# A change to a kernel

A Trainium2 kernel in raw Bass. Each change is traced through the code before it is run; then its result is given, and at the end why.

## The inputs

From the reference program:

~~~python
D_MODEL = 1024
BATCH = 1
SEQ = 256
DEPTH = 1
DEC_BATCH = 1
DEC_SEQ = 64
PAST_LEN = 512
CHUNK = 64
Q_BLOCK = 128
FOX_HD = 64
FOX_HEADS = (D_MODEL // 2) // FOX_HD
FOX_W = FOX_HEADS * FOX_HD
DIFF_HD = 64
DIFF_HEADS = (D_MODEL // 2) // (2 * DIFF_HD)
DIFF_W = DIFF_HEADS * 2 * DIFF_HD
MIX_WIDTH = FOX_W + DIFF_W
OFF_FQ = 0
OFF_FK = OFF_FQ + FOX_W
OFF_FV = OFF_FK + FOX_W
OFF_FF = OFF_FV + FOX_W
OFF_DQ = OFF_FF + FOX_HEADS
OFF_DK = OFF_DQ + DIFF_W
OFF_DV = OFF_DK + DIFF_W
IN_COLS = OFF_DV + DIFF_W
NUM_BUCKETS = 32
MAX_DISTANCE = 128
N_EXPERTS = 32
TOP_K = 4
D_FF = D_MODEL
SWIGLU_LIMIT = 7.0
SWIGLU_ALPHA = 1.702
PLE_DIM = 256
NORM_EPS = 1e-6
SUBLN_EPS = 1e-5
NEG_INF = -1e30
FORGET_BIAS_INIT = 2.0
kernel_name = "fox_diff_hybrid_moe_stream_step"
_drawn_inputs = setup_inputs
def setup_inputs(seed: int = 0) -> dict:
    key = jax.random.key(seed)
    ks = iter(jax.random.split(key, 40))
    f32 = jnp.float32
    def nrm(shape, scale=1.0):
        return jax.random.normal(next(ks), shape, f32) * scale
    inp = {}
    inp["x_prompt"] = nrm((BATCH, SEQ, D_MODEL))
    inp["x_sample"] = nrm((DEC_BATCH, DEC_SEQ, D_MODEL))
    inp["p_prompt"] = nrm((DEPTH, BATCH, SEQ, PLE_DIM))
    inp["p_sample"] = nrm((DEPTH, DEC_BATCH, DEC_SEQ, PLE_DIM))
    inp["cache_fox_k"] = nrm((DEPTH, DEC_BATCH, PAST_LEN, FOX_HEADS, FOX_HD))
    inp["cache_fox_v"] = nrm((DEPTH, DEC_BATCH, PAST_LEN, FOX_HEADS, FOX_HD))
    inp["cache_fox_logf"] = jax.nn.log_sigmoid(FORGET_BIAS_INIT + nrm((DEPTH, DEC_BATCH, PAST_LEN, FOX_HEADS)))
    inp["cache_diff_k"] = nrm((DEPTH, DEC_BATCH, PAST_LEN, DIFF_HEADS, 2, DIFF_HD))
    inp["cache_diff_v"] = nrm((DEPTH, DEC_BATCH, PAST_LEN, DIFF_HEADS, 2 * DIFF_HD))
    inp["g_mix"] = 1.0 + nrm((DEPTH, D_MODEL), 0.02)
    inp["w_in"] = nrm((DEPTH, D_MODEL, IN_COLS), D_MODEL ** -0.5)
    inp["b_forget"] = FORGET_BIAS_INIT + nrm((DEPTH, FOX_HEADS), 0.1)
    inp["diff_lambda"] = nrm((DEPTH, 4, DIFF_HD), 0.1)
    inp["diff_subln_g"] = 1.0 + nrm((DEPTH, 2 * DIFF_HD), 0.02)
    inp["rel_bias_table"] = nrm((NUM_BUCKETS, DIFF_HEADS), 0.1)
    inp["w_o"] = nrm((DEPTH, MIX_WIDTH, D_MODEL), MIX_WIDTH ** -0.5)
    inp["g_ffn"] = 1.0 + nrm((DEPTH, D_MODEL), 0.02)
    inp["w_router"] = nrm((DEPTH, D_MODEL, N_EXPERTS), D_MODEL ** -0.5)
    inp["b_router"] = nrm((DEPTH, N_EXPERTS), 0.01)
    inp["w_gate"] = nrm((DEPTH, N_EXPERTS, D_MODEL, D_FF), D_MODEL ** -0.5)
    inp["b_gate"] = nrm((DEPTH, N_EXPERTS, D_FF), 0.01)
    inp["w_up"] = nrm((DEPTH, N_EXPERTS, D_MODEL, D_FF), D_MODEL ** -0.5)
    inp["b_up"] = nrm((DEPTH, N_EXPERTS, D_FF), 0.01)
    inp["w_down"] = nrm((DEPTH, N_EXPERTS, D_FF, D_MODEL), D_FF ** -0.5)
    inp["b_down"] = nrm((DEPTH, N_EXPERTS, D_MODEL), 0.01)
    inp["g_ple"] = 1.0 + nrm((DEPTH, D_MODEL), 0.02)
    inp["w_ple_gate"] = nrm((DEPTH, D_MODEL, D_MODEL), D_MODEL ** -0.5)
    inp["w_ple_proj"] = nrm((DEPTH, PLE_DIM, D_MODEL), PLE_DIM ** -0.5)
    inp["g_final"] = 1.0 + nrm((D_MODEL,), 0.02)
    return inp
def setup_inputs(seed=0):
    import zlib
    import numpy as np
    out = dict(_drawn_inputs(seed))
    spreads = {}
    factors = {'b_gate': 8.0, 'b_up': 8.0, 'b_down': 8.0, 'g_ple': 44.966, 'g_final': 7.454}
    for name, (base, spread) in spreads.items():
        noise = np.random.default_rng([zlib.crc32(name.encode()), seed]).standard_normal(out[name].shape)
        drawn = base * np.exp(spread * noise) if base else spread * noise
        out[name] = jnp.asarray(drawn.astype(out[name].dtype))
    for name, factor in factors.items():
        out[name] = (out[name] * factor).astype(out[name].dtype)
    return out
~~~

## The kernel

This version passes the check below. Parts that the changes do not touch are left out, as marked.

~~~python
from contextlib import ExitStack
import itertools
import math
import numpy as np
import concourse.bass as bass
from concourse import mybir
F32 = mybir.dt.float32
BF16 = mybir.dt.bfloat16
I32 = mybir.dt.int32
U32 = mybir.dt.uint32
ALU = mybir.AluOpType
ACT = mybir.ActivationFunctionType
AXX = mybir.AxisListType.X
P = 128
D = 1024
DC = D // P
SEQ, DEC, PAST = 256, 64, 512
NTOK = SEQ + DEC
ROWS = [128, 128, 64]
COL = [64, 192, 0]
NT = 3
FH, HD = 8, 64
DH = 4
GW = 512
CHUNK = 64
OFF_FF = 3 * GW
# ... lines 27 to 41 left out
RIDERS = tuple(d + k + 1 for k, d in enumerate(DOUBLES))
# ... lines 43 to 49 left out
SC = [(0, 128), (128, 384), (384, 960)]
# ... lines 51 to 67 left out
def build(nc, A, O):
    ctx = ExitStack()
    with ctx:
# ... lines 71 to 74 left out
        ps = ctx.enter_context(nc.psum_tensor("ps", [P, 8, 512], F32))
        psf = ps[:, :, :].rearrange("p b n -> p (b n)")
        ring = sb("ring", [P, RING, DC * 512])
        early = sb("early", [P, 2, DC * 512])
        X = sb("X", [P, NT, D])
        H = sb("H", [P, NT, D])
        hT = sb("hT", [P, DC, NTOK])
        area = sb("area", [P, 9216])
        def piece(slot):
            return ring[:, slot, :].rearrange("p (c n) -> p c n", c=DC)
# ... lines 85 to 96 left out
        S = ring[:, 1, 0:4 * SW].rearrange("p (b n) -> p b n", b=4)
# ... lines 98 to 106 left out
        tokT = cut(GW).rearrange("p (c n s) -> p c n s", c=QC, n=2)
        actT = cut(GW).rearrange("p (c n s) -> p c n s", c=QC, n=2)
        tok_rows, gate, sig, up, act, yrow = [cut(GW) for _ in range(6)]
# ... lines 110 to 134 left out
        tokT_2 = cut(GW).rearrange("p (c n s) -> p c n s", c=QC, n=2)
# ... lines 136 to 148 left out
        wff = sb("wff", [P, DC, FH])
        wr = sb("wr", [P, DC, NE])
        br = sb("br", [P, NE])
        bf = sb("bf", [P, FH])
        subg = sb("subg", [P, P])
# ... lines 154 to 157 left out
        tabT = sb("tabT", [DH, NB])
        ss = sb("ss", [P, 4, NT])
        half = sb("half", [P, 12])
        ssd = sb("ssd", [P, NT, DH])
# ... lines 162 to 164 left out
        cc = sb("cc", [P, DH, NT])
# ... lines 166 to 180 left out
        bvec = ring[0:DH, 2, 3072:3840]
        zvec = ring[0:DH, 1, 0:768]
# ... lines 183 to 185 left out
        wout = [piece(3), piece(4)]
        wple = early[:, :, :].rearrange("p b n -> p (b n)").rearrange("p (c n) -> p c n", c=DC)
# ... lines 188 to 194 left out
        yscr = nc.dram_tensor("expert_rows", [NTOK * TOPK * 2, GW], F32, kind="Internal").ap()
        cscr = nc.dram_tensor("running_logs", [FH, KEYS], F32, kind="Internal").ap()
        rvec = nc.dram_tensor("rel_vector", [DH, 768], F32, kind="Internal").ap()
        rscr = nc.dram_tensor("rel_by_distance", [DH, P, 769], F32, kind="Internal").ap()
# ... lines 199 to 208 left out
        hT_ps, hT_sb = sem("hT_ps"), sem("hT_sb")
# ... lines 210 to 213 left out
        kr_ps, kr_sb = sem("kr_ps"), sem("kr_sb")
        s_ps, s_sb, exp_ok, prob_ok = sem("s_ps"), sem("s_sb"), sem("exp_ok"), sem("prob_ok")
        pt_ps, pt_sb, o_ps, o_sb = sem("pt_ps"), sem("pt_sb"), sem("o_ps"), sem("o_sb")
        sub_ss, sub_rstd, mixed_ok = sem("sub_ss"), sem("sub_rstd"), sem("mixed_ok")
# ... lines 218 to 236 left out
        OFF = {(1, "q"): OFF_D, (1, "k"): OFF_D + GW, (1, "v"): OFF_D + 2 * GW, (0, "q"): 0, (0, "k"): GW, (0, "v"): 2 * GW}
# ... lines 238 to 249 left out
        CHUNKS = [i for i, (x, kind, m) in enumerate(PRODUCTS) if kind != "v"]
# ... lines 251 to 254 left out
        def chunk(k):
            o = (k % CHUNK_SLOTS) * DC * P
            return chunks[:, o:o + DC * P].rearrange("p (c n) -> p c n", c=DC)
# ... lines 258 to 265 left out
        UNITS = [(1, u // 2, u % 2) for u in range(8)] + [(0, h // 2, h % 2) for h in range(8)]
        OUTS = [(2 * i, 2 * i + 1) for i in range(DH)] + [(8 + h,) for h in range(FH)]
        OUT_OF = {u: i for i, us in enumerate(OUTS) for u in us}
        NU, NO = len(UNITS), len(OUTS)
        PAIRS = NU // 2
        def outs_of(p):
            return [i for i, us in enumerate(OUTS) if 0 <= p < PAIRS and us[0] // 2 == p]
# ... lines 273 to 287 left out
        def _(sp):
            sp.dma_start(X[:, 0:2, :], A["x_prompt"][0].rearrange("(t p) n -> p t n", p=P)).then_inc(x_in, 16)
            sp.dma_start(X[0:DEC, 2, :], A["x_sample"][0]).then_inc(x_in, 16)
            for x, n in enumerate(("cache_fox_k", "cache_diff_k")):
# ... lines 292 to 298 left out
            def load_values(x):
                sp.dma_start(wv, w_in[:, :, OFF[x, "v"]:OFF[x, "v"] + GW]).then_inc(wv_in, 16)
            for k in range(4):
                load_chunk(k)
            load_values(1)
            for k in range(4, CHUNK_SLOTS):
                load_chunk(k)
            for x, n in enumerate(("cache_fox_v", "cache_diff_v")):
                sp.dma_start(vcache[x], A[n].rearrange(RE[n], p=P)).then_inc(vc_in, 16)
            def load(e, s, into=None, done=None):
                src = wexp[s // 2][bass.ds(e, 1), s % 2].rearrange("a p c n -> (a p) c n") if not isinstance(e, int) else wexp[s // 2][e, s % 2]
                sp.dma_start((ring if into is None else into)[:, s, :].rearrange("p (c n) -> p c n", c=QC), src).then_inc((done or wst)[s], 16)
            def wait_used(i, s):
                sp.wait_ge(piece_used, lin(i, PPI, s + 1))
            def load_logs(h):
                if h >= 2:
                    sp.wait_ge(s_sb, 2 * DH + h - 1)
                sp.dma_start(logs[:, h % 2, :], cscr[h:h + 1, :].to_broadcast([P, KEYS])).then_inc(logs_in[h % 2], 16)
            sp.wait_ge(ct_sb, 1)
            sp.dma_start(cscr[:, :], CT).then_inc(logs_out, 16)
            sp.wait_ge(logs_out, 16)
            load_logs(0)
            load_logs(1)
            sp.wait_ge(u_ps, EARLY)
            load_values(0)
            for k in range(CHUNK_SLOTS, len(CHUNKS)):
                sp.wait_ge(u_ps, CHUNKS[k - CHUNK_SLOTS] + 1)
                load_chunk(k)
            for h in range(2, FH):
                load_logs(h)
# ... lines 329 to 335 stand in the diff
            sp.wait_ge(out_dma, OUT_PRE)
            load(0, 0)
            sp.wait_ge(mixed_ok, 1)
            sp.wait_ge(o_ps, NO)
            for s in (1, 2, 5):
                load(0, s)
            sp.wait_ge(wo_ps, 2 * NT)
            for s in (3, 4):
                load(0, s)
            for s in range(2):
                load(1, s, early, ahead)
            for s in range(2):
                wait_used(FIRST, s)
                load(2, s)
            for s in range(2, PPI):
                wait_used(FIRST, s)
                load(1, s)
            sp.wait_ge(items_ok, 1)
            def loaded(i):
                return sp.value_load(loadtab[0:1, bass.ds(lin(i, 1), 1)], min_val=0, max_val=NE - 1)
            def load_around(i, between=None):
                e = loaded(item(i, 1))
                for s in range(2, PPI):
                    if s == 4 and between is not None:
                        sp.dma_start(wple[:, between * 4:between * 4 + 4, :],
                                     w_gate_rows[:, between * 4:between * 4 + 4, :]).then_inc(tail_in[0], 16)
                    wait_used(i, s)
                    load(e, s)
                e = loaded(item(i, 2))
                for s in range(2):
# ... lines 366 to 398 left out
            sp.dma_start(O["y_prompt"][0].rearrange("(t p) n -> p t n", p=P), H[:, 0:2, :]).then_inc(y_out, 16)
            sp.wait_ge(rows_ok, 4 * NT)
            sp.dma_start(O["y_sample"][0], H[0:DEC, 2, :]).then_inc(y_out, 16)
            sp.wait_ge(y_out, 32)
        @block.gpsimd
        def _(pool):
# ... lines 405 to 425 left out
            def power(tile, width, scale, eps, src_sem, src_n, dst_sem):
                pool.wait_ge(src_sem, src_n)
                link(g.tensor_scalar(tile, tile, scale, eps, ALU.mult, ALU.add))
# ... lines 429 to 438 left out
            for b, lo, hi in ranges:
                lo, hi = lo - first, hi - first + 1
                last = g.tensor_scalar(bvec[:, lo:hi], zvec[:, lo:hi], tabT[:, b:b + 1], None, ALU.add)
# ... lines 442 to 444 left out
            g.dma_start(rscr.rearrange("h p n -> p h n")[:, :, 0:768], rvec.unsqueeze(0).to_broadcast([P, DH, 768])).then_inc(rel_rows, 16)
            pool.wait_ge(rel_rows, 16)
            skew = bass.AP(rscr.tensor, P - 1, [[768, P], [769 * P, DH], [1, BW]])
# ... lines 448 to 451 left out
            for t in range(NT):
                r = ROWS[t]
                power(ssd[0:r, t, :], DH, 1.0 / P, SUB_EPS, sub_ss, t + 1, sub_rstd)
# ... lines 455 to 458 left out
            pool.wait_ge(kr_sb, 16)
# ... lines 460 to 462 left out
            pool.wait_ge(o_sb, NO)
# ... lines 464 to 496 left out
        def _(act_e):
# ... lines 498 to 504 left out
            for i, nm in enumerate(("g_mix", "g_ffn", "g_ple")):
# ... lines 506 to 508 left out
            def squares(k, t):
                r = ROWS[t]
                s.activation(H[0:r, t, :], X[0:r, t, :], ACT.Square, accum_out=ss[0:r, k, t:t + 1]).then_inc(sumsq, 1)
            def evac_T(k, gi):
                for j, c in enumerate((4, 5, 6, 7, 0, 1, 2, 3)):
                    act_e.wait_ge(hT_ps, DC * k + j + 1)
                    s.activation(hT[:, c, :], ps[:, c, 0:NTOK], ACT.Copy, scale=gT[:, 8 * gi + c:8 * gi + c + 1]).then_inc(hT_sb, 1)
# ... lines 516 to 520 left out
            s.dma_start(subg[:, :], A["diff_subln_g"].to_broadcast([P, P])).then_inc(small_in, 16)
# ... lines 522 to 543 left out
                ins.then_inc(u_sb, 1)
            for i in range(BEFORE):
                evac_product(i)
            act_e.wait_ge(zabs, 2)
            s.activation(lam[:, 2:4], lam[:, 0:2], ACT.Exp).then_inc(lse, 1)
            def evac_PT(i):
                act_e.wait_ge(pt_ps, i + 1)
                if i >= 2:
                    act_e.wait_ge(o_ps, i - 1)
                s.activation(PTs[:, i % 2, 0:384], ps[:, 4, 0:384], ACT.Copy)
                s.activation(PTs[:, i % 2, 384:640], ps[:, 5, 0:256], ACT.Copy)
                s.activation(PTs[0:64, i % 2, 640:704], ps[0:64, 5, 256:320], ACT.Copy).then_inc(pt_sb, 1)
            def evac_O(i):
                act_e.wait_ge(o_ps, i + 1)
                w, c0 = (P, GW + i * P) if i < DH else (HD, (i - DH) * HD)
                for t in range(NT):
                    r = ROWS[t]
                    u = OUTS[i][0]
                    last = s.activation(H[0:r, t, c0:c0 + w], ps[0:r, out_bank(i), t * P:t * P + w], ACT.Copy,
                                        scale=ri[0:r, u, t:t + 1])
                last.then_inc(o_sb, 1)
            def exponents(u):
                act_e.wait_ge(s_sb, u + 1)
                for t in range(NT):
                    r = ROWS[t]
                    v = S[0:r, u % 4, SC[t][0]:SC[t][1]]
                    last = s.activation(v, v, ACT.Exp, bias=mx[0:r, u, t:t + 1], accum_out=rs[0:r, u, t:t + 1])
                last.then_inc(exp_ok, 1)
            for p in range(PAIRS + 1):
                fills = iter(range(FILLED[p], FILLED[p + 1]))
# ... lines 574 to 589 stand in the diff
                    evac_O(o)
                for i in fills:
                    evac_product(i)
            for j, c in enumerate((4, 5, 6, 7, 0, 1, 2, 3)):
                act_e.wait_ge(hT_ps, DC + j + 1)
                s.activation(hT[:, c, :], ps[:, c, 0:NTOK], ACT.Copy).then_inc(hT_sb, 1)
            for t in range(NT):
                act_e.wait_ge(x1_ok, 2 * (t + 1))
                squares(1, t)
            for t in range(NT):
                r = ROWS[t]
                act_e.wait_ge(top_ok, t + 1)
                s.activation(w4[0:r, t, :], top[0:r, t, 0:TOPK], ACT.Exp, bias=wsum[0:r, 0, t:t + 1],
                             accum_out=wsum[0:r, 1, t:t + 1]).then_inc(w_exp, 1)
            def token_rows(i):
                act_e.wait_ge(rows_ps, lin(i, 1, 1))
                s.activation(tok_rows, ps[:, ROWS_BANK, :], ACT.Copy).then_inc(rows_sb, 1)
            def gate_sigmoid(i):
                act_e.wait_ge(g_sb, lin(i, 1, 1))
                s.activation(sig, gate, ACT.Sigmoid, scale=ALPHA).then_inc(sig_ok, 1)
            def act_columns(i):
                act_e.wait_ge(actT_ps, lin(i, 1, 1))
                s.activation(actT.rearrange("p c n s -> p (c n s)"), ps[:, ACT_BANK, :], ACT.Copy).then_inc(actT_ok, 1)
            def down_rows(i):
                act_e.wait_ge(yrow_free, lin(i, 1, 1))
                s.activation(yrow, ps[:, Y_BANK, :], ACT.Copy).then_inc(y_sb, 1)
            def trip(i, ld=None):
                gate_sigmoid(i)
                token_rows(item(i, 1))
                act_columns(i)
# ... lines 620 to 654 left out
            def evac_tile(t):
                r = ROWS[t]
                act_e.wait_ge(hT_ps, 2 * DC + t + 1)
                for c in range(DC):
                    ins = s.activation(hT[:, c, COL[t]:COL[t] + r], ps[:, 4 + c // 4, (c % 4) * P:(c % 4) * P + r],
                                       ACT.Copy, scale=gT[:, 16 + c:17 + c])
                ins.then_inc(hT_sb, 1)
# ... lines 662 to 665 left out
            for t in range(NT):
                r = ROWS[t]
                for h in range(2):
                    act_e.wait_ge(gt_ps, 2 * t + h + 1)
                    src = ps[0:r, gate_bank(t) + h, :] if t < 2 else down(ps[:, gate_bank(t), :], h)
                    s.activation(tsig[0:r, h * GW:(h + 1) * GW], src, ACT.Sigmoid).then_inc(tg_ok, 1)
# ... lines 672 to 676 left out
        def _(pe):
            T = nc.tensor
            def mm(out, lhsT, rhs, first, last):
                return T.matmul(out, lhsT, rhs, start=first, stop=last)
# ... lines 681 to 683 left out
            def rows_to_T(k, order, guard):
                for c in order:
                    guard(c)
                    for t in range(NT):
                        r = ROWS[t]
                        last = T.transpose(ps[:, c, COL[t]:COL[t] + r], H[0:r, t, c * P:(c + 1) * P], ident[0:r, 0:r])
                    last.then_inc(hT_ps, 1)
# ... lines 691 to 700 left out
            rows_to_T(0, (4, 5, 6, 7, 0, 1, 2, 3), lambda c: pe.wait_ge(kc_sb, c + 1) if c < 4 else None)
            cached_keys(1, lambda m: pe.wait_ge(hT_sb, m + 1))
            pe.wait_ge(hT_sb, DC)
            pe.wait_ge(ff_in, 32)
            pe.wait_ge(kc_sb, 7)
            for t in range(NT):
                r = ROWS[t]
                for c in range(DC):
                    last = mm(ps[0:r, 6, t * FH:(t + 1) * FH], hT[:, c, COL[t]:COL[t] + r], wff[:, c, :], c == 0, c == DC - 1)
            last.then_inc(ff_ps, 1)
            def cumsums():
# ... lines 712 to 714 left out
                for i in range(4):
                    mm(ps[0:FH, 5, i * P:PAST], LC[:, i, :], upto[:, 0:PAST - i * P], i == 0, i == 3)
                for i in range(4):
                    mm(ps[0:FH, 6, 0:DEC], LC[:, i, :], ones[:, 0:DEC], i == 0, False)
                mm(ps[0:FH, 6, 0:DEC], LF[0:DEC, 2, :], upto[0:DEC, 0:DEC], False, True)
                mm(ps[0:FH, 6, DEC:DEC + SEQ], LF[:, 0, :], upto[:, 0:SEQ], True, False)
                mm(ps[0:FH, 6, DEC + P:DEC + SEQ], LF[:, 1, :], upto[:, 0:P], False, True)
                q = NTOK
                mm(ps[:, 6, q:q + FH], upto[:, 0:P], LF[:, 0, :], True, True)
                mm(ps[:, 6, q + FH:q + 2 * FH], ones[:, :], LF[:, 0, :], True, False)
                mm(ps[:, 6, q + FH:q + 2 * FH], upto[:, 0:P], LF[:, 1, :], False, True)
                for i in range(4):
                    mm(ps[0:DEC, 6, q + 2 * FH:q + 3 * FH], ones[:, 0:DEC], LC[:, i, :], i == 0, False)
                mm(ps[0:DEC, 6, q + 2 * FH:q + 3 * FH], upto[0:DEC, 0:DEC], LF[0:DEC, 2, :], False, True).then_inc(ct_ps, 1)
            def project(i):
# ... lines 730 to 740 left out
                for c in range(DC):
                    if kind != "v":
                        last = mm(ps[:, b, 0:NTOK], chunk(k)[:, c, :], hT[:, c, :], c == 0, c == DC - 1)
                    elif m < 2:
                        last = mm(ps[:, b, :], hT[:, c, COL[m]:COL[m] + P], wv[:, c, :], c == 0, c == DC - 1)
                    else:
                        for n in range(2):
                            last = mm(down(ps[:, b, 0:256], n), hT[:, c, 0:DEC], wv[:, c, n * 256:(n + 1) * 256], c == 0, c == DC - 1)
# ... lines 749 to 753 left out
            def scores(p):
# ... lines 755 to 759 left out
                for t in range(NT):
                    lo, hi = SC[t]
                    key0 = {0: PAST + DEC, 1: PAST + DEC, 2: 0}[t]
                    cuts = [lo] + ([512] if lo < 512 < hi else []) + [hi]
                    for a0, a1 in zip(cuts, cuts[1:]):
                        parts.append((t, a0, a1, key0 + a0 - lo))
                for n, (t, a0, a1, k0) in enumerate(parts):
                    r = ROWS[t]
                    for hb in range(2):
                        pb, o = 64 * hb, 512 * score_bank(hb)
                        last = mm(psf[0:r, o + a0:o + a1], qT[x][pb:pb + HD, m, COL[t]:COL[t] + r], kT[x][pb:pb + HD, m, k0:k0 + a1 - a0], True, True)
                        if n == len(parts) - 1:
                            last.then_inc(s_ps, 1)
            def transpose_probs(i):
                pe.wait_ge(prob_ok, i + 1)
                if i >= 1:
                    pe.wait_ge(pt_sb, i)
                B = S[:, OUTS[i][0] % 4, :]
                for j in range(3):
                    T.transpose(ps[:, 4, j * P:(j + 1) * P], B[:, j * P:(j + 1) * P], ident[:, :])
                for j in range(4):
                    T.transpose(ps[:, 5, j * DEC:(j + 1) * DEC], B[0:DEC, 384 + j * P:384 + (j + 1) * P], ident[0:DEC, 0:DEC])
                T.transpose(ps[0:DEC, 5, 4 * DEC:5 * DEC], B[0:DEC, 896:960], ident[0:DEC, 0:DEC]).then_inc(pt_ps, 1)
            def values(i):
                x, w, c0 = (1, P, i * P) if i < DH else (0, HD, (i - DH) * HD)
                pe.wait_ge(pt_sb, i + 1)
                b = out_bank(i)
                if i == 9:
                    pe.wait_ge(u_sb, len(PRODUCTS))
                elif i > 0:
                    pe.wait_ge(o_sb, i - 1 if i > 9 else i)
                PT = PTs[:, i % 2, :]
                mm(ps[:, b, 0:w], PT[:, 0:P], vnew[x][:, 0, c0:c0 + w], True, True)
                mm(ps[:, b, P:P + w], PT[:, P:2 * P], vnew[x][:, 0, c0:c0 + w], True, False)
                mm(ps[:, b, P:P + w], PT[:, 2 * P:3 * P], vnew[x][:, 1, c0:c0 + w], False, True)
# ... lines 795 to 804 stand in the diff
                    for t in range(NT):
                        r = ROWS[t]
                        last = T.transpose(ps[0:r, g8 % 4, t * P:(t + 1) * P], kT[x][:, m, PAST + COL[t]:PAST + COL[t] + r], ident[:, :])
                    last.then_inc(kr_ps, 1)
            for p in range(PAIRS + 1):
                if p < PAIRS:
                    scores(p)
                if p == 1:
                    pe.wait_ge(u_sb, EARLY)
# ... lines 814 to 819 stand in the diff
                    transpose_probs(o)
                    for i in itertools.islice(fills, 1):
                        project(i)
# ... lines 823 to 838 stand in the diff
                    for h in range(2):
                        last = mm(down(ps[:, 4, :], h), hT[:, c, 0:DEC], wout[h][:, c, :], c == 0, c == DC - 1)
                        if c == DC - 1:
                            last.then_inc(wo_ps, 1)
            def normed_to_T(t):
                r = ROWS[t]
                if t > 0:
                    pe.wait_ge(hn_sb, t)
                for c in range(DC):
                    pe.wait_ge(x1_ok, 2 * t + 1 + c // 4)
                    last = T.transpose(ps[:, 6 + c // 4, (c % 4) * P:(c % 4) * P + r], X[0:r, t, c * P:(c + 1) * P], ident[0:r, 0:r])
                last.then_inc(hn_ps, 1)
            def logits(t):
                r = ROWS[t]
                pe.wait_ge(hn_sb, t + 1)
                pe.wait_ge(x1_ok, t + 1)
# ... lines 855 to 861 stand in the diff
            project_out(1, 0)
            normed_to_T(0)
            project_out(1, 1)
            pe.wait_ge(small_in, 16 * 6)
            logits(0)
            normed_to_T(1)
            project_out_sample()
            logits(1)
            normed_to_T(2)
            logits(2)
            def positions(t, t2):
                r = ROWS[t]
                pe.wait_ge(mask_ok, t2 + 1)
                return mm(ps[0:r, POS_BANKS[t], t * NE:(t + 1) * NE], (ones if t2 < t else below)[0:ROWS[t2], 0:r], mask[0:ROWS[t2], t2, :], t2 == 0, t2 == t)
            def counts(t):
                r = ROWS[t]
                pe.wait_ge(mask_ok, t + 1)
                return mm(ps[:, COUNT_BANK, NT * NE:NT * NE + 1], mask4[0:r, t, :], ones[0:r, 0:1], t == 0, t == NT - 1)
            pe.wait_ge(x1_ok, 2 * NT)
            for t, t2 in ((0, 0), (1, 0), (1, 1), (2, 0), (2, 1)):
                positions(t, t2)
            for t in range(NT):
                pe.wait_ge(mask_ok, t + 1)
                if t == 2:
                    counts(0)
                    counts(1)
                    positions(2, 2).then_inc(pos_ps, 1)
                last = mm(ps[:, TAB_BANK, 0:NE], ones[0:ROWS[t], :], mask[0:ROWS[t], t, :], t == 0, t == NT - 1)
            last.then_inc(tally_ps, 1)
            counts(2).then_inc(need_ps, 1)
            def gather(i):
                pe.wait_ge(pick_ok, lin(i, 1, 1))
                for t in range(NT):
                    r = ROWS[t]
                    for n in range(2):
                        last = mm(down(ps[:, ROWS_BANK, :], n), pick[0:r, t, :], H[0:r, t, n * GW:(n + 1) * GW], t == 0, t == NT - 1)
                last.then_inc(rows_ps, 1)
                for t in range(NT):
                    r = ROWS[t]
                    for n in range(2):
                        last = mm(down(ps[:, NUM_BANK, 0:1], n), pick[0:r, t, :], slotc[0:r, t:t + 1], t == 0, t == NT - 1)
# ... lines 903 to 910 left out
            def bias(r, b):
                for n in range(2):
                    mm(down(ps[:, b, :], n), sel, bparts[:, r, n * GW:(n + 1) * GW], True, False)
            def rows_of(w, s, stat, b):
                w = w[:, s, :].rearrange("p (c n) -> p c n", c=QC)
                for c in range(QC):
                    for n in range(2):
                        last = mm(down(ps[:, b, :], n), stat[:, c, s % 2, :], w[:, c, n * GW:(n + 1) * GW], False, s % 2 == 1 and c == QC - 1)
# ... lines 919 to 992 left out
            def tables():
                pe.wait_ge(pair_ok, 1)
                mm(ps[0:1, TAB_BANK, 128:128 + EXTRA], eid, pairs, True, True)
                mm(ps[:, TAB_BANK, 160:160 + EXTRA], pair_of, pairs, True, True).then_inc(table_ps, 1)
# ... lines 997 to 999 left out
            mm(ps[:, TAB_BANK, 100:101], below[:, :], need, True, True)
            mm(ps[0:1, TAB_BANK, 101:102], need, ones[:, 0:1], True, True).then_inc(rank_ps, 1)
# ... lines 1002 to 1017 left out
            for c in range(2):
                for t in range(NT):
                    r = ROWS[t]
                    last = T.transpose(ps[:, c, COL[t]:COL[t] + r], prow[0:r, t, c * P:(c + 1) * P], ident[0:r, 0:r])
# ... lines 1022 to 1024 left out
            def tile_to_T(t):
                r = ROWS[t]
                pe.wait_ge(rows_ok, 2 * NT + t + 1)
                for c in range(DC):
                    last = T.transpose(ps[:, 4 + c // 4, (c % 4) * P:(c % 4) * P + r], H[0:r, t, c * P:(c + 1) * P], ident[0:r, 0:r])
                last.then_inc(hT_ps, 1)
            def project_ple(t):
# ... lines 1032 to 1034 left out
                for h in range(2):
                    for c in range(2):
                        last = mm(ps[0:r, ple_bank(t) + h, :], pT[:, c, COL[t]:COL[t] + r], wproj[:, c, h * GW:(h + 1) * GW], c == 0, c == 1)
# ... lines 1038 to 1044 left out
            for t in range(NT):
                r = ROWS[t]
                pe.wait_ge(hT_sb, 2 * DC + t + 1)
                if t == 0:
                    pe.wait_ge(tail_in[0], 32)
                if t == 2:
                    for c in range(DC):
                        for h in range(2):
                            last = mm(down(ps[:, gate_bank(t), :], h), hT[:, c, 0:DEC], wple[:, c, h * GW:(h + 1) * GW], c == 0, c == DC - 1)
                            if c == DC - 1:
                                last.then_inc(gt_ps, 1)
                    continue
                for h in range(2):
                    for c in range(DC):
                        last = mm(ps[0:r, gate_bank(t) + h, :], hT[:, c, COL[t]:COL[t] + r], wple[:, c, h * GW:(h + 1) * GW], c == 0, c == DC - 1)
# ... lines 1060 to 1063 left out
        def _(dve):
# ... lines 1065 to 1071 left out
            def scaled_rows(k, t):
                r = ROWS[t]
                dve.wait_ge(rstd_ok, NT * k + t + 1)
                return V.tensor_scalar(H[0:r, t, :], X[0:r, t, :], ss[0:r, k, t:t + 1], None, ALU.mult)
# ... lines 1076 to 1081 left out
            for g8 in range(8):
                dve.wait_ge(kc_ps, g8 + 1)
                V.tensor_copy(kT[g8 // 4][:, g8 % 4, 0:PAST], ps[:, g8, :]).then_inc(kc_sb, 1)
# ... lines 1085 to 1091 left out
            V.scalar_tensor_tensor(z[:, 1, :], z[:, 0, :], -1.0, z[:, 0, :], ALU.mult, ALU.max).then_inc(zabs, 1)
            dve.wait_ge(lse, 1)
            V.scalar_tensor_tensor(LF[:, :, :].rearrange("p t h -> p (t h)"), z[:, 0, :], 0.0, z[:, 3, :], ALU.min, ALU.subtract).then_inc(lf_ok, 1)
            for i in range(2):
                ins = V.tensor_tensor(dlam[:, 128 * i:128 * i + 64], dlam[:, 128 * i:128 * i + 64], dlam[:, 128 * i + 64:128 * i + 128], ALU.mult)
# ... lines 1097 to 1106 left out
            link(V.tensor_scalar(subg[:, :], subg[:, :], 1.0 - LAMBDA_INIT, None, ALU.mult))
            dve.wait_ge(rel_in, 16)
            link(V.memset(relb[0:CHUNK, :, 576:640], NEG))
            def new_key_rows():
                for g8 in range(8):
                    x, m = g8 // 4, g8 % 4
                    dve.wait_ge(kr_ps, g8 + 1)
                    V.tensor_copy(krow[x][:, 0:2, m * P:(m + 1) * P],
                                  ps[:, g8 % 4, 0:2 * P].rearrange("p (t n) -> p t n", t=2)).then_inc(kr_sb, 1)
                    V.tensor_copy(krow[x][0:DEC, 2, m * P:(m + 1) * P], ps[0:DEC, g8 % 4, 2 * P:3 * P]).then_inc(kr_sb, 1)
            def scores(u):
                x, m, hb = UNITS[u]
                dve.wait_ge(s_ps, u + 1)
# ... lines 1120 to 1122 left out
                h = u - 2 * DH
# ... lines 1124 to 1137 left out
                        r = ROWS[t]
                        own = S[0:r, u % 4, SC[t][1] - r:SC[t][1]]
                        ins = V.tensor_tensor(own, own, causal[0:r, PAST:PAST + r], ALU.add)
                    link(ins)
                for t in range(NT):
                    r = ROWS[t]
                    ins = V.tensor_reduce(mx[0:r, u, t:t + 1], S[0:r, u % 4, SC[t][0]:SC[t][1]], AXX, ALU.max)
                link(ins)
                for t in range(NT):
                    r = ROWS[t]
                    ins = V.tensor_scalar(mx[0:r, u, t:t + 1], mx[0:r, u, t:t + 1], -1.0, None, ALU.mult)
                ins.then_inc(s_sb, 1)
            def weights(i):
                us = OUTS[i]
                dve.wait_ge(exp_ok, us[-1] + 1)
                for u in us:
                    for t in range(NT):
                        r = ROWS[t]
                        ins = V.reciprocal(ri[0:r, u, t:t + 1], rs[0:r, u, t:t + 1])
                if len(us) == 1:
                    ins.then_inc(prob_ok, 1)
                    return
                link(ins)
                for t in range(NT):
                    r = ROWS[t]
                    ins = V.scalar_tensor_tensor(cc[0:r, i, t:t + 1], rs[0:r, us[0], t:t + 1], lam[0:r, 1:2], ri[0:r, us[1], t:t + 1], ALU.mult, ALU.mult)
                link(ins)
                for t in range(NT):
                    r = ROWS[t]
                    c = slice(*SC[t])
# ... lines 1168 to 1173 stand in the diff
                    weights(o)
                if p == 5:
                    dve.wait_ge(o_sb, DH)
                    for t in range(NT):
                        r = ROWS[t]
                        if t == 2:
                            dve.wait_ge(sub_ss, 1)
                        for hh in range(DH):
                            v = H[0:r, t, GW + hh * P:GW + (hh + 1) * P]
# ... lines 1183 to 1196 stand in the diff
            link(V.tensor_copy(parts, bias32))
            for k in (2, 1):
                v = bias32[0:k * NE, :]
                link(V.tensor_tensor(v, v, parts[0:k * NE, :], ALU.subtract))
                ins = V.tensor_copy(parts[0:k * NE, :], v)
                if k == 2:
                    link(ins)
            ins.then_inc(bias_part, 1)
            def add_out(t, h):
                r = ROWS[t]
                dve.wait_ge(wo_ps, 2 * t + h + 1)
                src = ps[0:r, 2 * t + h, :] if t < 2 else down(ps[:, 4, :], h)
                V.tensor_tensor(X[0:r, t, h * GW:(h + 1) * GW], src, X[0:r, t, h * GW:(h + 1) * GW], ALU.add).then_inc(x1_ok, 1)
            def normed_T(t):
                r = ROWS[t]
                dve.wait_ge(hn_ps, t + 1)
                V.tensor_tensor(hT[:, :, COL[t]:COL[t] + r], psf[:, 6 * 512:8 * 512].rearrange("p (c n) -> p c n", n=P)[:, :, 0:r],
                                gT[:, 8:16].unsqueeze(2).to_broadcast([P, DC, r]), ALU.mult).then_inc(hn_sb, 1)
            def route(t):
                r = ROWS[t]
                dve.wait_ge(lg_ps, t + 1)
                dve.wait_ge(rstd_ok, NT + t + 1)
                link(V.scalar_tensor_tensor(L[0:r, t, :], ps[0:r, t, 0:NE], ss[0:r, 1, t:t + 1], br[0:r, :], ALU.mult, ALU.add))
                link(V.max(out=top[0:r, t, :], in_=L[0:r, t, :]))
                link(V.max_index(out=topi[0:r, t, :], in_max=top[0:r, t, :], in_values=L[0:r, t, :]))
                link(V.tensor_copy(topf[0:r, t, :], topi[0:r, t, :]))
                V.tensor_scalar(wsum[0:r, 0, t:t + 1], top[0:r, t, 0:1], -1.0, None, ALU.mult).then_inc(top_ok, 1)
                link(V.tensor_scalar(masks[0:r, 0, t, :], iota_e[0:r, :], topf[0:r, t, 0:1], None, ALU.is_equal))
                for k in range(1, TOPK):
                    ins = V.scalar_tensor_tensor(masks[0:r, k, t, :], iota_e[0:r, :], topf[0:r, t, k:k + 1], masks[0:r, k - 1, t, :], ALU.is_equal, ALU.add)
# ... lines 1227 to 1253 left out
            for t in range(NT):
                r = ROWS[t]
                ins = V.tensor_scalar(slotv[0:r, t, 0:NE], place[0:r, t, :], -1.0, tok4[0:r, t:t + 1], ALU.mult, ALU.add)
# ... lines 1257 to 1259 left out
            for t in range(NT):
                r = ROWS[t]
                ins = V.scalar_tensor_tensor(posm[0:r, t, 0:NE], ps[0:r, POS_BANKS[t], t * NE:(t + 1) * NE], 1.0, mask[0:r, t, :], ALU.add, ALU.mult)
# ... lines 1263 to 1272 left out
            def row_table(i):
                dve.wait_ge(num_ps, lin(i, 1, 1))
                V.tensor_scalar(rowtab[:, bass.ds(lin(i, 1), 1)], ps[:, NUM_BANK, 0:1], 2.0, far[:, 0:1], ALU.mult, ALU.add).then_inc(rownum_ok, 1)
            def token_columns(i, tokT=tokT):
                dve.wait_ge(tokT_ps, lin(i, 1, 1))
                g = gE[:, :, :].rearrange("p h c -> p c h").unsqueeze(3).to_broadcast([P, QC, 2, SLOTS])
                V.tensor_tensor(tokT, ps[:, TOK_BANK, :].rearrange("p (c n s) -> p c n s", c=QC, n=2), g, ALU.mult).then_inc(tok_ok, 1)
            def expert_of(i):
                return i[1] if i[0] is None and i[1] < STATIC else dve.value_load(itemtab[0:1, bass.ds(lin(i, 1), 1)], min_val=0, max_val=NE - 1)
            def gate_rows(i, b):
                V.tensor_scalar(gate, ps[:, b, :], LIMIT, None, ALU.min).then_inc(g_sb, 1)
                dve.wait_ge(sig_ok, lin(i, 1, 1))
                V.tensor_tensor(gate, gate, sig, ALU.mult)
            def act_rows(i, b):
                V.tensor_scalar(up, ps[:, b, :], LIMIT, -LIMIT, ALU.min, ALU.max).then_inc(up_sb, 1)
                dve.wait_ge(up_sb, lin(i, 1, 1))
                V.scalar_tensor_tensor(act, up, 1.0, gate, ALU.add, ALU.mult).then_inc(act_ok, 1)
# ... lines 1290 to 1303 left out
            def double(k):
# ... lines 1305 to 1312 left out
                V.tensor_tensor(gate, gate, sig, ALU.mult)
# ... lines 1314 to 1329 left out
            def exchange(place, e):
                V.tensor_scalar(swap, iota_e, float(place), None, ALU.is_equal)
                V.tensor_scalar(there, order, e, None, ALU.is_equal)
                V.tensor_scalar(moved[:, 0:1], order[:, place:place + 1], -1.0, e, ALU.mult, ALU.add)
                link(V.tensor_scalar(moved[:, 1:2], order[:, place:place + 1], e, None, ALU.subtract))
                link(V.scalar_tensor_tensor(here, swap, moved[:, 0:1], order, ALU.mult, ALU.add))
                link(V.scalar_tensor_tensor(order, there, moved[:, 1:2], here, ALU.mult, ALU.add))
            dve.wait_ge(tally_ps, 1)
            V.tensor_copy(order, iota_e)
            link(V.scalar_tensor_tensor(score, ps[:, TAB_BANK, 0:NE], float(NE), iota_e, ALU.mult, ALU.add))
            link(V.scalar_tensor_tensor(score, iota_e, float(STATIC), score, ALU.is_ge, ALU.mult))
# ... lines 1341 to 1347 left out
            V.scalar_tensor_tensor(need, covered, 0.0, need, ALU.is_equal, ALU.mult).then_inc(need_ok, 1)
# ... lines 1349 to 1353 left out
            V.tensor_scalar(pairs, iota_x, rank, need, ALU.is_equal, ALU.mult).then_inc(pair_ok, 1)
# ... lines 1355 to 1364 left out
            for k in range(ND + 1):
                lo, hi = starts[k], starts[k + 1]
                V.tensor_copy(tabf[0:1, lo + k:hi + k], order[0:1, lo:hi])
                if k < ND:
                    V.tensor_copy(tabf[0:1, hi + k:hi + k + 1], two[0:1, k:k + 1])
# ... lines 1370 to 1373 left out
            for t in range(NT):
# ... lines 1375 to 1377 left out
                ins = V.tensor_scalar(w4[0:r, t, :], w4[0:r, t, :], wsum[0:r, 2, t:t + 1], None, ALU.mult)
# ... lines 1379 to 1398 left out
            def combine(t):
                r = ROWS[t]
                for k in range(TOPK):
                    dve.wait_ge(yg[t][k], 16)
                    ins = V.scalar_tensor_tensor(X[0:r, t, :], Yg[t][0:r, k, :], w4[0:r, t, k:k + 1], X[0:r, t, :], ALU.mult, ALU.add)
# ... lines 1404 to 1406 left out
            def close(t):
                r = ROWS[t]
                dve.wait_ge(rstd_ok, 3 * NT + t + 1)
                V.scalar_tensor_tensor(H[0:r, t, :], X[0:r, t, :], ss[0:r, 3, t:t + 1], gfin[0:r, :], ALU.mult, ALU.mult).then_inc(rows_ok, 1)
# ... lines 1411 to 1414 left out
            for t in range(NT):
                r = ROWS[t]
                dve.wait_ge(pj_sb, t + 1)
                for h in range(2):
                    dve.wait_ge(tg_ok, 2 * t + h + 1)
                    c = slice(h * GW, (h + 1) * GW)
                    tlink(V.tensor_tensor(tsig[0:r, c], ple[0:r, t, c], tsig[0:r, c], ALU.mult))
# ... lines 1422 to 1434 left out
_OUTS = [("y_prompt", (1, SEQ, D)), ("y_sample", (1, DEC, D)),
         ("fk_p", (1, 1, SEQ, GW)), ("fv_p", (1, 1, SEQ, GW)), ("logf_p", (1, 1, SEQ, FH)),
         ("dk_p", (1, 1, SEQ, GW)), ("dv_p", (1, 1, SEQ, GW)),
         ("fk_s", (1, 1, DEC, GW)), ("fv_s", (1, 1, DEC, GW)), ("logf_s", (1, 1, DEC, FH)),
         ("dk_s", (1, 1, DEC, GW)), ("dv_s", (1, 1, DEC, GW))]
_SHAPES = {"fk": (FH, HD), "fv": (FH, HD), "dk": (DH, 2, HD), "dv": (DH, 2 * HD)}
def kernel(**inputs):
# ... lines 1442 to 1444 left out
    arrays, ins, outs = {}, {}, {}
# ... lines 1446 to 1448 left out
        ins[name] = nc.dram_tensor("in_" + name, arr.shape, F32, kind="ExternalInput").ap()
    for name, shape in _OUTS:
        outs[name] = nc.dram_tensor("out_" + name, shape, F32, kind="ExternalOutput").ap()
    build(nc, ins, outs)
# ... lines 1453 to 1460 left out
~~~

## The check

Each version is built for the chip and then run in the instruction-level simulator with its race detector on. The run must end, and the outputs must be finite and agree with the reference within bounds. A version can fail by a data race, a semaphore race, a deadlock, NaN or inf, wrong values, a read of memory that it has not written, or a refusal by the build. The simulator fills memory that was never written with NaN and refuses most reads of bytes that still belong to an earlier tile.

## Change 1, to the kernel above

~~~diff
--- before.py
+++ after.py
@@ -329,7 +329,7 @@
             sp.wait_ge(u_ps, len(PRODUCTS))
             for h in range(2):
                 sp.dma_start(wout[h], w_o[:, :, h * GW:(h + 1) * GW]).then_inc(wout_in, 16)
-            sp.wait_ge(kr_ps, 8)
+            sp.wait_ge(s_ps, NU)
             for r, nm in enumerate(("b_gate", "b_up", "b_down")):
                 for k in range(3):
                     sp.dma_start(bias32[k * NE:(k + 1) * NE, r * D:(r + 1) * D], A[nm][0]).then_inc(bias_in, 16)
@@ -574,16 +574,20 @@
                 outs = outs_of(p - 1)
                 for i in itertools.islice(fills, 1):
                     evac_product(i)
-                last = p == PAIRS - 1
-                if p < PAIRS and not last:
-                    exponents(2 * p)
+                if p >= PAIRS - 1:
+                    for j, o in enumerate(outs):
+                        evac_PT(o)
+                    for j, o in enumerate(outs):
+                        if p < PAIRS:
+                            exponents(2 * p + j)
+                        evac_O(o)
+                    continue
+                exponents(2 * p)
                 if not outs:
                     exponents(1)
                 for j, o in enumerate(outs):
                     evac_PT(o)
-                    if j == 0 and last:
-                        exponents(2 * p)
-                    if j == 0 and p < PAIRS:
+                    if j == 0:
                         exponents(2 * p + 1)
                     for i in itertools.islice(fills, 1):
                         evac_product(i)
@@ -795,10 +799,10 @@
                 for j in range(4):
                     mm(ps[0:DEC, b, 2 * P:2 * P + w], PT[:, 384 + j * DEC:384 + (j + 1) * DEC], vcache[x][:, j, c0:c0 + w], j == 0, False)
                 mm(ps[0:DEC, b, 2 * P:2 * P + w], PT[0:DEC, 640:704], vnew[x][0:DEC, 2, c0:c0 + w], False, True).then_inc(o_ps, 1)
-            def new_key_rows():
+            def new_key_rows(lo, hi):
                 pe.wait_ge(u_sb, len(PRODUCTS))
                 pe.wait_ge(s_sb, NU)
-                for g8 in range(8):
+                for g8 in range(lo, hi):
                     x, m = g8 // 4, g8 % 4
                     if g8 >= 4:
                         pe.wait_ge(kr_sb, 2 * (g8 - 3))
@@ -814,6 +818,17 @@
                     pe.wait_ge(ct_sb, 1)
                     pe.wait_ge(vc_in, 32)
                 fills = iter(range(FILLED[p], FILLED[p + 1]))
+                if p >= PAIRS - 1:
+                    first_out, second_out = outs_of(p - 1)
+                    transpose_probs(first_out)
+                    if p == PAIRS:
+                        new_key_rows(0, 4)
+                    transpose_probs(second_out)
+                    values(first_out)
+                    if p == PAIRS:
+                        new_key_rows(4, 8)
+                    values(second_out)
+                    continue
                 for i in itertools.islice(fills, 1):
                     project(i)
                 for o in outs_of(p - 1):
@@ -823,16 +838,19 @@
                     values(o)
                 for i in fills:
                     project(i)
-                if p == PAIRS - 1:
-                    new_key_rows()
-            pe.wait_ge(o_sb, NO)
+            def out_rows_guard(c):
+                if c >= 6:
+                    pe.wait_ge(o_sb, NO + c - 7)
+                if c == 0:
+                    pe.wait_ge(kr_sb, 16)
             pe.wait_ge(mixed_ok, 1)
-            pe.wait_ge(kr_sb, 16)
-            rows_to_T(1, (4, 5, 6, 7, 0, 1, 2, 3), lambda c: None)
+            rows_to_T(1, (4, 5, 6, 7, 0, 1, 2, 3), out_rows_guard)
             def project_out(t, h):
                 r = ROWS[t]
-                for c in range(DC):
-                    last = mm(ps[0:r, 2 * t + h, :], hT[:, c, COL[t]:COL[t] + r], wout[h][:, c, :], c == 0, c == DC - 1)
+                for j, c in enumerate((4, 5, 6, 7, 0, 1, 2, 3)):
+                    if t == 0 and h == 0:
+                        pe.wait_ge(hT_sb, DC + j + 1)
+                    last = mm(ps[0:r, 2 * t + h, :], hT[:, c, COL[t]:COL[t] + r], wout[h][:, c, :], j == 0, j == DC - 1)
                 last.then_inc(wo_ps, 1)
             def project_out_sample():
                 for c in range(DC):
@@ -855,7 +873,6 @@
                 for c in range(DC):
                     last = mm(ps[0:r, t, 0:NE], hT[:, c, COL[t]:COL[t] + r], wr[:, c, :], c == 0, c == DC - 1)
                 last.then_inc(lg_ps, 1)
-            pe.wait_ge(hT_sb, 2 * DC)
             pe.wait_ge(wout_in, 32)
             project_out(0, 0)
             project_out(0, 1)
@@ -1168,6 +1185,14 @@
                     ins = V.scalar_tensor_tensor(S[0:r, us[0] % 4, c], S[0:r, us[1] % 4, c], cc[0:r, i, t:t + 1], S[0:r, us[0] % 4, c], ALU.mult, ALU.add)
                 ins.then_inc(prob_ok, 1)
             for p in range(PAIRS):
+                if p == 7:
+                    dve.wait_ge(sub_rstd, NT)
+                    for t in range(NT):
+                        r = ROWS[t]
+                        for hh in range(DH):
+                            v = H[0:r, t, GW + hh * P:GW + (hh + 1) * P]
+                            ins = V.scalar_tensor_tensor(v, v, ssd[0:r, t, hh:hh + 1], subg[0:r, :], ALU.mult, ALU.mult)
+                    ins.then_inc(mixed_ok, 1)
                 scores(2 * p)
                 scores(2 * p + 1)
                 for o in outs_of(p):
@@ -1183,14 +1208,6 @@
                             ins = V.scalar_tensor_tensor(squares_of[0:r, t % 2, hh * P:(hh + 1) * P], v, 1.0, v, ALU.mult, ALU.mult,
                                                          accum_out=ssd[0:r, t, hh:hh + 1])
                         ins.then_inc(sub_ss, 1)
-                if p == 7:
-                    dve.wait_ge(sub_rstd, NT)
-                    for t in range(NT):
-                        r = ROWS[t]
-                        for hh in range(DH):
-                            v = H[0:r, t, GW + hh * P:GW + (hh + 1) * P]
-                            ins = V.scalar_tensor_tensor(v, v, ssd[0:r, t, hh:hh + 1], subg[0:r, :], ALU.mult, ALU.mult)
-                    ins.then_inc(mixed_ok, 1)
             new_key_rows()
             parts = bparts.rearrange("p r n -> p (r n)")
             dve.wait_ge(bias_in, 16 * 9)
~~~

### Trace

1. Hunks, in order.
 - SP: the wait before the nine `bias32` loads changes from `kr_ps` 8 to `s_ps` NU.
 - ACT loop: for p = 7 and 8 the order becomes both `evac_PT`, then `exponents(2p+j)` (p = 7 only) and `evac_O` alternately. Touches `PTs`, banks 4/5, `S`, `H`, `exp_ok`, `pt_sb`, `o_sb`.
 - PE: `new_key_rows` takes a range of g8; banks 0-3, `kr_ps`, `kr_sb`.
 - PE loop: p = 7 and 8 get a path of their own, with the key rows split between p = 8's transposes and values.
 - PE after the loop: the waits on `o_sb` NO and `kr_sb` 16 move into `out_rows_guard`; `project_out` takes c in order 4..7, 0..3 and waits on `hT_sb` only for (0, 0).
 - PE: the wait `hT_sb` 2*DC before `wout_in` goes.
 - DVE: the `mixed_ok` block moves from the end of p = 7 to its start.

2. Counts. DH = 4 and FH = 8 give NU = 16, NO = 12, PAIRS = 8. `outs_of(6)` is 8, 9 and `outs_of(7)` is 10, 11, so the new unpacking of two outs is legal at p = 7 and p = 8. `outs_of(0)` to `outs_of(3)` hold one out each and stay on the old path.

3. ACT exponents. Trip p = 0 has no outs and runs units 0 and 1. A middle trip, p = 4, runs 8 and then 9 at j = 0. Trip p = 7 runs 14 and 15; p = 8 runs none. Each unit runs once and in order, so `exp_ok` reaches 16 as before.

4. Does the new order deadlock at p = 7? PE `transpose_probs(9)` needs `prob_ok` 10, from DVE `weights(9)` at p = 6, and `pt_sb` 9, from `evac_PT(8)`. That needs `pt_ps` 9 and `o_ps` 7, both already due. `evac_PT(9)` needs `pt_ps` 10 and `o_ps` 8. `values(8)` needs `pt_sb` 9 and `o_sb` 8; `values(9)` needs `pt_sb` 10 and `u_sb` at its total. ACT then runs exponents 14, `evac_O(8)` with `o_ps` 9, exponents 15 and `evac_O(9)`. No cycle appears in the printed waits. The `FILLED` values are left out; if products remained for p = 7 they would be skipped, and that cannot be read here.

5. Trip p = 8. `transpose_probs(10)` needs `prob_ok` 11 and `pt_sb` 10. Key rows 0-3 need `s_sb` 16. `transpose_probs(11)` needs `prob_ok` 12 and `pt_sb` 11; `evac_PT(10)` needs `o_ps` 9. `values(10)` needs `o_sb` 9. Key rows 4-7 need `kr_sb` 2, 4, 6, 8, which DVE gives after `weights(11)`, itself waiting on `exp_ok` 16 from ACT's p = 7. `values(11)` needs `o_sb` 10 and `pt_sb` 12. Every one is produced by an instruction that does not depend on its waiter.

6. PTs slots and banks 4/5. `evac_PT(10)` rewrites slot 0 after `o_ps` 9, so after `values(8)`; `evac_PT(11)` rewrites slot 1 after `o_ps` 10. Banks 4/5 are rewritten by `transpose_probs(i)` only after `pe.wait_ge(pt_sb, i)`. Both are ordered.

7. DVE move. `dve.wait_ge(sub_rstd, NT)` stands before the in-place writes, and the pool's `power` waits on `sub_ss`, which DVE raised at p = 5. The written columns of H start at GW; the concurrent `evac_O(8..11)` write columns below 512. No overlap.

8. SP wait. `kr_ps` 8 also implied `s_sb` NU and the reads of `kT` in PE's `new_key_rows`; `s_ps` 16 implies that the score matmuls are done, but neither of these. Where `bias32` lies is left out, so this stays open. `mixed_ok` also comes earlier, but `sp.wait_ge(o_ps, NO)` follows it and covers `S` in ring slot 1, because `values(11)` follows the last transposes.

9. `out_rows_guard`. Banks 4 and 5 were last read by `evac_PT(11)`, and `values(11)` waited for `pt_sb` 12. At c = 6 the wait is `o_sb` 11, at c = 7 it is 12, which needs out 10 in bank 6 and out 11 in bank 7; `out_bank` is left out. Order c = 0..3 comes after `o_sb` 12, so the fox columns of H are complete, and `kr_sb` 16 guards banks 0-3 against DVE's copies. The transposes themselves are guarded as far as the print shows.

10. `project_out(0, 0)`. Does it touch a bank that ACT still reads? `rows_to_T(1, ...)` writes the transposes of column c into `ps[:, c, ...]`, so bank 0 holds c = 0. ACT empties in order 4, 5, 6, 7, 0, 1, 2, 3 with `s.activation(hT[:, c, :], ps[:, c, 0:NTOK], ...).then_inc(hT_sb, 1)`. `hT_sb` starts at 8 from the first round, so c = 4 gives 9, and bank 0's copy, fifth, gives 13.

11. PE at j = 0 waits on `hT_sb`, DC + 0 + 1 = 9, then issues `mm(ps[0:r, 2 * t + h, :], ...)` with t = h = 0: bank 0, all 128 partitions, 512 columns, start true. At value 9 only bank 4 has been emptied. ACT's read of `ps[:, 0, 0:320]` may come three copies later, and no wait of PE orders the write after it.

12. Can another wait order it? The removed `pe.wait_ge(hT_sb, 2 * DC)` demanded 16 and did so before. What remains is `pe.wait_ge(wout_in, 32)`, a load that waits for none of these copies. `hT_ps` orders ACT after PE's transposes, not PE's next write after ACT's read. The waits for j = 1..4 reach 13 only at j = 4, after the matmuls j = 0..3 have already written bank 0. The in-order PE queue says nothing about ACT.

13. Consequences. The Trainium skill's PSUM page states that a TensorE write and a ScalarE access to one bank and quadrant at once is a collision, and that engines need semaphores between them. Here even without same-cycle overlap, the c = 0 transposes are overwritten before ACT copies them, so `hT[:, 0, :]` would take partial products. `project_out(0, 1)` writes bank 1 after the j = 7 wait has reached 16, so later tiles are safe.

14. Weighing. The unordered pair in step 11 exists on every schedule: PE's write of bank 0 is released at 9 and ACT's read of bank 0 signals only at 13. Wrong values would follow, but the race detector should meet the conflicting accesses first. Steps 8 and 9 leave possible further races that unseen lines decide. The forecast is a data race in PSUM bank 0 between `project_out(0, 0)` and ACT's copy of column block 0.

Verdict before the run: it fails with a data race (chance of passing: 4 in 100).

### Result

The version failed with a data race.

~~~text
PsumBankConflict: PSUM bank conflict (core 0): Activation READ(ps) and the earlier PE WRITE(ps) both use PSUM bank 0, partitions 0-31, and nothing orders them: the earlier instruction is PE instruction #599 and engine Activation is only synchronized with PE instructions through #587.
Prior Instruction I-2012 :  PE Matmult wait:S[hT_sb]>=11 out=[dt.float32@ps_set:[[4096, 128], [1, 512]]] in=[dt.float32@ring_set+15360:[[24576, 128], [1, 512]], dt.float32@hT_set+1984:[[2560, 128], [1, 128]]] start_tensor_calc=False stop_tensor_calc=False tile_size=(128, 128) tile_position=(0, 0) 
Current Instruction I-1062 : ACT Activation wait:S[hT_ps]>=13 out=[dt.float32@hT_set:[[2560, 128], [1, 320]]] in=[dt.float32@ps_set:[[4096, 128], [1, 320]], 0, 1, 0] func=ActivationFunctionType.Copy  update:S[hT_sb]++1
~~~

## Trying a fix

Steps 11 and 12 found this fault. PE #599, waiting for `hT_sb` 11, is the c = 6 matmul into bank 0; ACT's read, waiting for `hT_ps` 13, is the c = 0 copy. The first bank 0 write needs `hT_sb` 13; later projections already follow 16.

~~~diff
--- before.py
+++ after.py
@@ -850,5 +850,5 @@
                 for j, c in enumerate((4, 5, 6, 7, 0, 1, 2, 3)):
                     if t == 0 and h == 0:
-                        pe.wait_ge(hT_sb, DC + j + 1)
+                        pe.wait_ge(hT_sb, DC + max(j, 4) + 1)
                     last = mm(ps[0:r, 2 * t + h, :], hT[:, c, COL[t]:COL[t] + r], wout[h][:, c, :], j == 0, j == DC - 1)
                 last.then_inc(wo_ps, 1)
~~~

The first five matmuls now wait for 13, which ACT signals after reading bank 0; the last three still wait for 14, 15 and 16. ACT's copies need only `hT_ps`, raised before the projection, so no cycle forms, and no count changes. The remaining risk is a fault that this one hid: the earlier `bias32` loads rest on an unseen placement. The failing run got as far as these copies without a complaint about them, which makes that risk small. Chance of passing: 88 in 100.

The patched version passed the check.

The pass confirms the cause and that the wait for 13 suffices in the simulator; the patched version was not run on a chip. The patch cures the fault: 13 is the count of bank 0's copy. It gives up the overlap of matmuls j = 0 to 3 with the copies of banks 5, 6, 7 and 0. Bank 4 is free at 9, so a first product there could keep more, with `add_out` changed to match. No other hunk was tested alone.

## Why change 1 failed

The rule is the message's: accesses of two engines to one PSUM bank in the same quadrant of 32 partitions need an ordering edge. Before the change `pe.wait_ge(hT_sb, 2 * DC)` supplied it.

The Trainium skill's PSUM page says a TensorE write and a ScalarE read at once in one bank and quadrant raise a collision error with wrong reads. Without overlap in time, a write that lands first replaces the transposes. On the chip the result could therefore be wrong (not run).

The trace in hindsight. The trace's forecast was right. Steps 10 to 12 decided it.

Step 13 is too firm in "are overwritten before ACT copies them": the code fixes no order, so they may be; in this run the message names the PE write as the earlier. "Wrong values would follow" in step 14 is too firm for the same reason.

Steps 4, 8 and 9 left `FILLED`, the place of `bias32` and `out_bank` open. The patched version passed with those hunks unchanged, which settles the doubts for the checker only; no second fault was named.

To carry over. When one wait for a whole round of PSUM evacuations is split into a wait per operand block, check the output bank as well: the first matmul must also wait for the copy that empties the bank it writes.
